# A change to a kernel

A Trainium2 kernel in raw Bass. Each change is traced through the code before it is run; then its result is given, and at the end why.

## The inputs

From the reference program:

~~~python
D_MODEL = 2048
BATCH = 1
SEQ = 256
DEPTH = 2
N_MIXERS = 2
NORM_EPS = 1e-6
ATT_HEADS = 16
ATT_HEAD_DIM = D_MODEL // ATT_HEADS
ATT_WIDTH = ATT_HEADS * ATT_HEAD_DIM
MOBA_BLOCK = 256
MOBA_TOPK = 3
MOBA_QCHUNK = 16
ROPE_THETA = 10000.0
MLSTM_HEADS = 8
MLSTM_V_WIDTH = 2 * D_MODEL
MLSTM_V_DIM = MLSTM_V_WIDTH // MLSTM_HEADS
MLSTM_QK_DIM = MLSTM_V_DIM // 2
MLSTM_QK_WIDTH = MLSTM_HEADS * MLSTM_QK_DIM
MLSTM_CONV = 4
MLSTM_CHUNK = 64
MLSTM_IN_WIDTH = 2 * MLSTM_QK_WIDTH + 3 * MLSTM_V_WIDTH + 2 * MLSTM_HEADS
kernel_name = "hybrid_moba_mlstm_adaln"
_drawn_inputs = setup_inputs
def setup_inputs(seed: int = 0) -> dict:
    key = jax.random.key(seed)
    ks = jax.random.split(key, 16)
    d = D_MODEL
    n_att = (DEPTH + 1) // 2
    n_ml = DEPTH // 2
    nrm = jax.random.normal
    x = nrm(ks[0], (BATCH, SEQ, d), jnp.float32)
    c = nrm(ks[1], (BATCH, d), jnp.float32)
    norm_w = 1.0 + 0.02 * nrm(ks[2], (DEPTH, d), jnp.float32)
    ada_w = nrm(ks[3], (DEPTH, d, 3 * d), jnp.float32) * d ** -0.5
    ada_b = 0.02 * nrm(ks[4], (DEPTH, 3 * d), jnp.float32)
    att_w_in = nrm(ks[5], (n_att, d, 4 * ATT_WIDTH), jnp.float32) * d ** -0.5
    att_q_norm = 1.0 + 0.02 * nrm(ks[6], (n_att, ATT_HEAD_DIM), jnp.float32)
    att_k_norm = 1.0 + 0.02 * nrm(ks[7], (n_att, ATT_HEAD_DIM), jnp.float32)
    att_w_out = nrm(ks[8], (n_att, ATT_WIDTH, d), jnp.float32) * ATT_WIDTH ** -0.5
    mlstm_w_in = nrm(ks[9], (n_ml, d, MLSTM_IN_WIDTH), jnp.float32) * d ** -0.5
    i_bias = 0.1 * nrm(ks[10], (n_ml, MLSTM_HEADS), jnp.float32)
    f_bias = 3.0 + 3.0 * jax.random.uniform(ks[11], (n_ml, MLSTM_HEADS), jnp.float32)
    mlstm_gate_b = jnp.concatenate([i_bias, f_bias], axis=-1)
    mlstm_conv_w = nrm(ks[12], (n_ml, MLSTM_CONV, 2 * MLSTM_QK_WIDTH), jnp.float32) * MLSTM_CONV ** -0.5
    mlstm_norm_w = 1.0 + 0.02 * nrm(ks[13], (n_ml, MLSTM_V_WIDTH), jnp.float32)
    mlstm_w_out = nrm(ks[14], (n_ml, MLSTM_V_WIDTH, d), jnp.float32) * MLSTM_V_WIDTH ** -0.5
    return {"x": x, "c": c, "norm_w": norm_w, "ada_w": ada_w, "ada_b": ada_b,
            "att_w_in": att_w_in, "att_q_norm": att_q_norm, "att_k_norm": att_k_norm,
            "att_w_out": att_w_out, "mlstm_w_in": mlstm_w_in, "mlstm_gate_b": mlstm_gate_b,
            "mlstm_conv_w": mlstm_conv_w, "mlstm_norm_w": mlstm_norm_w, "mlstm_w_out": mlstm_w_out}
def setup_inputs(seed=0):
    import zlib
    import numpy as np
    out = dict(_drawn_inputs(seed))
    spreads = {}
    factors = {'norm_w': 6.063, 'att_q_norm': 8.0, 'att_k_norm': 8.0, 'mlstm_norm_w': 8.0}
    for name, (base, spread) in spreads.items():
        noise = np.random.default_rng([zlib.crc32(name.encode()), seed]).standard_normal(out[name].shape)
        drawn = base * np.exp(spread * noise) if base else spread * noise
        out[name] = __import__('jax').numpy.asarray(drawn.astype(out[name].dtype))
    for name, factor in factors.items():
        out[name] = (out[name] * factor).astype(out[name].dtype)
    return out
~~~

## The kernel

This version passes the check below. Parts that the changes do not touch are left out, as marked.

~~~python
from contextlib import ExitStack
import concourse.bass as bass
from concourse import mybir
ALU = mybir.AluOpType
ACT = mybir.ActivationFunctionType
AX = mybir.AxisListType
F32 = mybir.dt.float32
F32R = mybir.dt.float32r
BF16 = mybir.dt.bfloat16
P = 128
D = 2048
SEQ = 256
NT = SEQ // P
KT = D // P
# ... lines 15 to 19 left out
QK1 = H1 * DK
VW1 = H1 * DV
TAPS = 4
# ... lines 23 to 25 left out
NC = 512
KG = 2
UNIT = KT // KG
BODY = 5 * UNIT
# ... lines 30 to 35 stand in the diff
    return [(u, g, r) for r in places]
BLOCKS0 = [
    [(Q_, 0, 0), (K_, 0, 0)] + unit0(Z_, 0, (0, 1)) + [(Q_, 0, 1)] + unit0(Z_, 1, (0, 1)) + [(K_, 0, 1)]
    + unit0(Z_, 2, (0, 1)) + [(V_, 0, 0), (V_, 0, 1)] + unit0(V_, 1, (0, 1)),
# ... lines 40 to 47 left out
GROUP0 = [0, START, START + 3 * UNIT, START + 7 * UNIT]
LAST0 = GROUP0[G0 - 1] + BODY
def order0():
    out = [g for b in BLOCKS0 for g in b]
    for g in range(1, G0):
        out += [(u, g, r) for u in ((Q_, K_), (Q_, K_, V_), (Q_, K_, V_, Z_))[g - 1] for r in range(UNIT)]
        out += [(O_, g - 1, r) for r in range(UNIT)]
    return out + [(O_, G0 - 1, r) for r in range(UNIT)]
# ... lines 56 to 65 left out
def build(nc, x, c, norm_w, ada_w, ada_b, att_w_in, att_q_norm, att_k_norm, att_w_out,
# ... lines 67 to 71 left out
    ada = [ada_w[l].rearrange("(t p) (s n) -> p t s n", p=P, n=D) for l in range(2)]
# ... lines 73 to 75 left out
    ctx = ExitStack()
    with ctx:
        def sb(name, shape, dt=F32):
            return ctx.enter_context(nc.sbuf_tensor(name, shape, dt))
        raw = sb("raw", [P, LEAD, KG * NC])
        w_hi = sb("w_hi", [P, LEAD, KG * NC], F32R)
# ... lines 82 to 87 stand in the diff
        ada_raw = sb("ada_raw", [P, ADA_SLOTS, 2, NC])
        ada_acc = sb("ada_acc", [P, 2, 2, NC])
        ada_bias = sb("ada_bias", [P, 2, NC])
        gate = sb("gate", [P, D])
        scale_c = sb("scale_c", [P, 2, KT])
        shift_c = sb("shift_c", [P, 2, KT])
# ... lines 94 to 102 left out
        norm_c = sb("norm_c", [P, 2 * KT])
        vnorm_c = sb("vnorm_c", [P, VW1 // P])
        conv_c = sb("conv_c", [P, 2 * QK1 // P, TAPS])
        with ExitStack() as layer0_only:
            rope_a, rope_b = (layer0_only.enter_context(nc.sbuf_tensor(n, [P, 2, NT, HD], F32))
                              for n in ("rope_a", "rope_b"))
        v1_lo = sb("v1_lo", [P, NT, NC], F32R)
# ... lines 110 to 113 left out
        a_dram = nc.dram_tensor("a_scratch", (H1, SEQ), F32, kind="Internal").ap()
        stat = sb("stat", [P, 112])
        with ExitStack() as shared_space:
            work = shared_space.enter_context(nc.sbuf_tensor("work", [P, 9728 + 4 * (SEQ + 3)], F32))
        sb("work_cv", [P, 1024])
        v1_hi = sb("v1_hi", [P, NT, NC], F32R)
        sb("work_gates", [P, 5888 - 2048])
        pT1_hi = sb("pT1_hi", [P, 3 * P], F32R)
        sb("work_decays", [P, 9344 - 6272])
        pT1_lo = sb("pT1_lo", [P, 3 * P], F32R)
        sb("work_rest", [P, 4 * (SEQ + 3)])
        def part(a, n, pat=None, **kw):
# ... lines 126 to 132 stand in the diff
        rows_n = work[0:2 * KT, 9088:9216]
        rows_v = work[0:VW1 // P, 9216:9344]
        h_full = part(4096, 1024, "p (b n) -> p b n", b=2)
        qk_in = part(0, 2048, "p (s t h d) -> p s t h d", s=2, t=NT, h=HG)
        qkT = part(0, 2048, "p (h s t) -> p h s t", h=HG, s=2)
        rot = part(2048, 2048, "p (s t h d) -> p s t h d", s=2, t=NT, h=HG)
        pT0 = part(2048, 1536, "p (h n) -> p h n", h=HG)
        swapped = part(4096, 1024, "p (t h d) -> p t h d", t=NT, h=HG)
        v0 = part(5120, 1024, "p (t n) -> p t n", t=NT)
        p0 = part(7168, 1536, "p (h n) -> p h n", h=HG)
        dump0 = part(7168, 1024, "p (t h d) -> p t h d", t=NT, h=HG)
        y0 = part(8704, 1024, "p (t n) -> p t n", t=NT)
        z_work = part(6144, 1024, "p (t n) -> p t n", t=NT)
        z0 = [z_work, gate[:, 0:NT * NC].rearrange("p (t n) -> p t n", t=NT),
              gate[:, NT * NC:2 * NT * NC].rearrange("p (t n) -> p t n", t=NT), z_work]
        v_pad = part(9728, 1024, "p (t n) -> p t n", t=NT)
        v_of = [v0, v_pad, v0, v0]
        parts = [z0[0], z0[1], z0[2], v_pad]
        xnT = stream[:].rearrange("p t n -> p (t n)").rearrange("p (k s) -> p k s", s=SEQ)
        cv = part(0, 1024, "p (j t) -> p j t", j=4)
        o1 = part(2048, 1024, "p (t n) -> p t n", t=NT)
        z1 = part(3072, 1024, "p (t n) -> p t n", t=NT)
        y1 = part(4096, 1024, "p (t n) -> p t n", t=NT)
        decay = part(5120, 384)
        p1 = part(5504, 384)
        a_bc = part(6272, H1 * 384, "p (h n) -> p h n", h=H1)
        qk_tok = y1
        qk_pad = part(9728, 4 * (SEQ + 3), "p (j t) -> p j t", j=4)
        i_row = work[0:H1, 2048:2304]
        f_row = work[0:H1, 2304:2560]
        e_row = work[0:H1, 2560:2816]
        log_f = work[0:H1, 2816:3072]
        cum_f = work[0:H1, 3072:3328]
        a_row = work[0:H1, 3328:3584]
        m_row = work[0:H1, 3584:3840]
        m_tot = work[0:H1, 3840:4096]
        ident = const[:, C_ID:C_ID + P]
        tri = const[:, C_TRI:C_TRI + SEQ]
# ... lines 171 to 184 left out
        coef1 = stat[:, 92:94]
        neg_m = sb("neg_m", [P, NT, H1])
        floor_m = sb("floor_m", [P, NT, H1])
# ... lines 188 to 193 stand in the diff
        neg_m_flat = neg_m[:].rearrange("p t h -> p (t h)")
        floor_flat = floor_m[:]
        both = [ctx.enter_context(nc.psum_tensor(f"proj{a}", [P, NT, NC], F32)) for a in range(2)]
        mixes = [ctx.enter_context(nc.psum_tensor(f"mix{a}", [P, 2, NC], F32)) for a in range(2)]
        proj = [[both[a][:, t, :] for t in range(NT)] for a in range(2)]
        mix = [mixes[i // 2][:, i % 2, :] for i in range(4)]
        def sem(name):
            return ctx.enter_context(nc.semaphore(name))
        consts_in, rows_in, norms_in, gates_in = (sem(n) for n in (
            "consts_in", "rows_in", "norms_in", "gates_in"))
        x_in, x_again, ones_set, rows_turned = (sem(n) for n in (
            "x_in", "x_again", "ones_set", "rows_turned"))
        cond_ready, rows_out, masks_ready, rope_table = (sem(n) for n in (
            "cond_ready", "rows_out", "masks_ready", "rope_table"))
        pad_zeroed, half_set, hi_ready, lo_ready = (sem(n) for n in (
            "pad_zeroed", "half_set", "hi_ready", "lo_ready"))
        granule_used, ada_tile, ada_bias_in, ada_summed = (sem(n) for n in (
            "granule_used", "ada_tile", "ada_bias_in", "ada_summed"))
        gate_out, mod_out, bias_zeroed, in_evac = (sem(n) for n in (
            "gate_out", "mod_out", "bias_zeroed", "in_evac"))
        out_part, out_evac, xsq_ready, xss_ready = (sem(n) for n in (
            "out_part", "out_evac", "xsq_ready", "xss_ready"))
        xrs_step, xn_act, xn_dve, ht_done = (sem(n) for n in (
            "xrs_step", "xn_act", "xn_dve", "ht_done"))
        h_act, h_ready, rope_part, rope_done = (sem(n) for n in (
            "h_act", "h_ready", "rope_part", "rope_done"))
        qk_rs_step, qkt_done, qkT_ready, s0_done = (sem(n) for n in (
            "qk_rs_step", "qkt_done", "qkT_ready", "s0_done"))
        max_step, p0_ready, inv0_ready, pt0_done = (sem(n) for n in (
            "max_step", "p0_ready", "inv0_ready", "pt0_done"))
        pT0_ready, pv0_done, y_done, yt_done = (sem(n) for n in (
            "pT0_ready", "pv0_done", "y_done", "yt_done"))
        y_hi_ready, y_lo_ready, gate_hi_ready, gate_lo_ready = (sem(n) for n in (
            "y_hi_ready", "y_lo_ready", "gate_hi_ready", "gate_lo_ready"))
        gates_done, g_step, g_act, gate_zeroed = (sem(n) for n in (
            "gates_done", "g_step", "g_act", "gate_zeroed"))
        row_step, a_stored, a_in, bc_masked = (sem(n) for n in (
            "row_step", "a_stored", "a_in", "bc_masked"))
        m_done, mask_step = (sem(n) for n in ("m_done", "mask_step"))
        neg_m_ready, floor_ready, conv_step, qk1_ready = (sem(n) for n in (
            "neg_m_ready", "floor_ready", "conv_step", "qk1_ready"))
        s1_done, d1_ready, p1_ready, den_step = (sem(n) for n in (
            "s1_done", "d1_ready", "p1_ready", "den_step"))
        pt1_done, pT1_ready, pv1_done, sq1_ready = (sem(n) for n in (
            "pt1_done", "pT1_ready", "pv1_done", "sq1_ready"))
        coef_step, y_part, x1_step, x1_chunk = (sem(n) for n in (
            "coef_step", "y_part", "x1_step", "x1_chunk"))
        stored, stream_zeroed, gate_summed = (sem(n) for n in (
            "stored", "stream_zeroed", "gate_summed"))
        xnT_act, z_copied, z_added, z_ready, xsq_dve, h_full_ready, x1_sum = (sem(n) for n in (
            "xnT_act", "z_copied", "z_added", "z_ready", "xsq_dve", "h_full_ready", "x1_sum"))
# ... lines 245 to 253 stand in the diff
        def number(it, c):
            return it * BODY + c
        def two_loads(n):
            later = n - NG0 - HEAD
            return NG0 <= n < NG0 + UNIT or 0 <= later < (H1 - 1) * BODY and later % BODY < UNIT
        def fills(it, c):
# ... lines 260 to 262 left out
            body = range(NG0 + HEAD, NG0 + HEAD + UNIT)
            return it * (BODY // LEAD + sum(n % LEAD == c % LEAD for n in body)) + sum(1 + two_loads(n) for n in same)
        MOD, GATE = 0, 1
        ADA_LATE = 4 * KT
        ADA_GATE0 = ADA_LATE + 4 * KT
        ADA_GATE1 = ADA_GATE0 + 2 * KT
        SUM_AFTER = {10: 1, 21: 2, 36: 3}
        SUM_MOD1 = {70: 4, 87: 5, 95: 6, 110: 7}
        Z_COPIES = ((0, 3), (1, 6), (2, 9), (3, 13))
# ... lines 272 to 278 stand in the diff
            at = {}
            spans = ((-LEAD, 14, KT), (9, 2, 5), (11, 10, 11), (21, 2, 5), (23, 13, 11), (40, 103, 6 * KT))
            n = KT
# ... lines 282 to 312 left out
        def load_raw(sp, it, c, src):
            wait(sp, lo_ready, number(it, c) - LEAD + 1)
            sp.dma_start(raw[:, c % LEAD, :].rearrange("p (t n) -> p t n", t=KG), src
                         ).then_inc(raw_in[c % LEAD], 16)
        def load0(sp, c):
# ... lines 318 to 320 left out
            else:
                load_raw(sp, 0, c, w_in0[:, KG * r:KG * r + KG, u * D + g * NC:u * D + (g + 1) * NC])
        def load_in1(sp, h, it, c, i):
            u, t0 = i // UNIT, KG * (i % UNIT)
            if u == 0:
                wait(sp, lo_ready, number(it, c) - LEAD + 1)
                dst = raw[:, c % LEAD, :].rearrange("p (t j n) -> p t j n", t=KG, j=2)
                for j in range(2):
                    sp.dma_start(dst[:, :, j, :], w_in1[:, t0:t0 + KG, bass.ds(h * DK + j * QK1, DK)]
                                 ).then_inc(raw_in[c % LEAD], 16)
            else:
                load_raw(sp, it, c, w_in1[:, t0:t0 + KG, bass.ds(2 * QK1 + (u - 1) * VW1 + h * DV, NC)])
# ... lines 333 to 338 stand in the diff
            else:
                kind, layer, b = GATE, (n - ADA_GATE0) // (2 * KT), (n - ADA_GATE0) // KT % 2
            cols = [slice(0, 2), slice(b * NC, (b + 1) * NC)] if kind == MOD else \
                [slice(2, 3), slice(b * 2 * NC, (b + 1) * 2 * NC)]
            if n % KT == 0:
# ... lines 344 to 354 stand in the diff
                    load_in1(sp, it + 1, it, NG0 + HEAD + i, i)
                else:
                    load_out(sp, w_out1, it, it, NG0 + HEAD + i, i - HEAD)
                for a in at.get(i - LEAD, []):
                    load_ada(sp, ADA_GATE1 + KT + a)
        def sp_program(sp):
            sp.dma_start(rows_c, c[0].rearrange("(t p) -> t p", p=P)).then_inc(c_in, 16)
            sp.dma_start(const[:], consts[:, 0:C_COS]).then_inc(consts_in, 16)
            sp.dma_start(rows_n, norm_w.rearrange("l (t p) -> (l t) p", p=P)).then_inc(c_in, 16)
# ... lines 364 to 374 stand in the diff
                    load_ada(sp, n)
                if i == 20:
                    sp.dma_start(trig, consts[:, C_COS:C_ALL].rearrange("p (s t d) -> p s t d", s=2, t=NT)
# ... lines 378 to 380 left out
                if i == START:
# ... lines 382 to 385 left out
                    sp.dma_start(gate_w[:], w_in1[:, :, 2 * QK1 + 3 * VW1:]).then_inc(gates_in, 16)
                if i == X_AGAIN:
                    sp.wait_ge(ada_tile, ADA_GATE1)
                    for q in range(CHUNKS):
                        sp.dma_start(ada_raw[:, q], x_v[:, :, q * NC:(q + 1) * NC]).then_inc(x_again, 16)
# ... lines 391 to 401 left out
            for q in range(UNIT):
                load_out(sp, w_out1, H1 - 1, 0, base + q, q)
            for q in range(CHUNKS):
                sp.wait_ge(out_evac, 2 + CHUNKS * (G0 + H1 - 1) + q + 1)
                sp.dma_start(out_v[:, :, q * NC:(q + 1) * NC], stream[:, :, q * NC:(q + 1) * NC]
                             ).then_inc(stored, 16)
            sp.wait_ge(stored, 16 * CHUNKS)
        def hi(act, it, c):
            act.wait_ge(raw_in[c % LEAD], fills(it, c) * 16)
            wait(act, granule_used, number(it, c) - LEAD + 1)
            act.activation(w_hi[:, c % LEAD, :], raw[:, c % LEAD, :], ACT.Copy).then_inc(hi_ready, 1)
        def squares(act, layer, q):
            if layer == 0:
# ... lines 415 to 417 left out
            for t in range(1 if layer and q == CHUNKS - 1 else NT):
                act.activation(xn[:, t, q * NC:(q + 1) * NC], stream[:, t, q * NC:(q + 1) * NC],
                               ACT.Square, scale=float(D) ** -0.5, accum_out=xsq[:, t, q:q + 1]
                               ).then_inc(xsq_ready, 1)
        def norm_act(act, layer):
            act.wait_ge(xrs_step, layer + 1)
            for q in range(CHUNKS):
                if layer == 1 and q > 1:
                    h_make(act, 1, 2 * (q - 2))
                    h_make(act, 1, 2 * (q - 2) + 1)
                act.activation(xn[:, 0, q * NC:(q + 1) * NC], stream[:, 0, q * NC:(q + 1) * NC],
                               ACT.Copy, scale=xrs[:, 0:1]).then_inc(xn_act, 1)
        def turn_bank(layer, q):
            return mix[q % 4] if layer or q < 4 else proj[q // 2 % 2][q % 2]
        def xnT_evac(act, q):
# ... lines 433 to 446 stand in the diff
                act.wait_ge(ht_done, UNIT + q + 1)
            else:
                act.wait_ge(xnT_act, q + 1)
            wait(act, h_ready, UNIT * layer + q - 1)
            for k in range(2):
                kt = 2 * q + k
# ... lines 453 to 459 stand in the diff
                               scale=scale_c[:, layer, kt:kt + 1],
                               bias=shift_c[:, layer, kt:kt + 1]).then_inc(h_act, 1)
        def z_copy(act, j, c):
            act.wait_ge(granule_used, c + 1)
            act.activation(parts[j], mixes[1][:], ACT.Copy).then_inc(z_copied, 1)
# ... lines 465 to 468 left out
        def q_evac(act, g, c):
            wait(act, s0_done, g)
            qk_evac(act, g, 0, c)
        def qk_evac(act, g, u, c):
            act.wait_ge(granule_used, c + 1)
            ps = pair0(u, g, UNIT - 1)
            act.activation(qk_in[:, u].rearrange("p t h d -> p t (h d)"), ps[:], ACT.Copy)
            wait(act, in_evac, in0(g, u) - 1)
# ... lines 477 to 482 left out
        def vz_evac(act, g, u, c, dst, func=ACT.Copy):
            act.wait_ge(granule_used, c + 1)
            act.activation(dst, pair0(u, g, UNIT - 1)[:], func).then_inc(in_evac, 1)
        def copy_evac(act, u, end, dst, func=ACT.Copy):
            act.wait_ge(granule_used, end)
            act.activation(dst, both[u % 2][:], func).then_inc(in_evac, 1)
        def qkT_evac(act, g):
            act.wait_ge(qkt_done, g + 1)
            for i in range(2):
                op = act.activation(qkT[:, 2 * i:2 * i + 2].rearrange("p h s t -> p h (s t)"), mixes[i][:], ACT.Copy)
            op.then_inc(qkT_ready, 1)
        def exp0(act, g):
            act.wait_ge(max_step, 2 * g + 2)
            for h in range(HG):
                for t in range(NT):
                    a, b = (0, P) if t == 0 else (P, 3 * P)
                    i = t * HG + h
                    op = act.activation(p0[:, h, a:b], mix[h][:, a:b], ACT.Exp, scale=q_scale[:, i:i + 1],
                                        bias=neg_max[:, i:i + 1], accum_out=row_sum[:, i:i + 1])
# ... lines 502 to 507 left out
        def y_hi_act(act, n, scales=None, y_hi=y_hi[:]):
# ... lines 509 to 511 left out
            else:
                for f in range(4):
                    op = act.activation(y_hi[:, f, :], mix[2 + f // 2][:, (f % 2) * SEQ:(f % 2 + 1) * SEQ], ACT.Copy,
                                        scale=vnorm_c[:, bass.ds(scales * 4 + f, 1)])
# ... lines 516 to 520 left out
        def qk_copy(act, h, end):
            act.wait_ge(granule_used, end)
            act.activation(qk_tok, both[0][:], ACT.Copy).then_inc(in_evac, 1)
# ... lines 524 to 531 left out
        def decay1(act, h):
# ... lines 533 to 535 left out
            for t in range(NT):
                a, b = (0, P) if t == 0 else (P, 3 * P)
                op = act.activation(decay[:, a:b], a_bc_flat[:, bass.ds(h * 384 + a, b - a)], ACT.Exp,
                                    bias=neg_m_flat[:, bass.ds(h + t * H1, 1)])
            op.then_inc(d1_ready, 1)
        def pT1_evac(act, h):
            act.wait_ge(pt1_done, h + 1)
            act.activation(pT1_hi[:], mix[1][:, 0:3 * P], ACT.Copy).then_inc(pT1_hi_ready, 1)
        def v1_evac(act, h, end):
            act.wait_ge(granule_used, end)
            act.activation(v1_hi[:], both[1][:], ACT.Copy).then_inc(v1_hi_ready, 1)
# ... lines 547 to 570 left out
        def merged(*tables):
            out = {}
            for t in tables:
                for i, tasks in t.items():
# ... lines 575 to 578 left out
        def act_program(act):
            act.wait_ge(consts_in, 16)
            act.activation(mask_b[:], const[:, C_MASK:C_MASK + P], ACT.Copy)
            act.activation(ident_b[:], ident, ACT.Copy).then_inc(masks_ready, 1)
            act.wait_ge(rows_turned, 1)
            act.activation(cond[:], proj[1][0][:, 0:KT], ACT.Silu).then_inc(cond_ready, 1)
            for q in range(CHUNKS):
                squares(act, 0, q)
            norm_act(act, 0)
# ... lines 588 to 595 stand in the diff
                 54: [lambda: exp0(act, 0)], 58: [lambda: pT0_evac(act, 0)], 60: [lambda: z_silu(act)],
                 65: [lambda: y_hi_act(act, 0)], 68: [lambda: gates_hi(act)]},
                *[{GROUP0[g] + 7: [lambda g=g: q_evac(act, g, GROUP0[g] + 7)],
                   GROUP0[g] + 15: [lambda g=g: qk_evac(act, g, 1, GROUP0[g] + 15)],
# ... lines 600 to 611 left out
            for q in range(4, UNIT):
                h_make(act, 1, q)
# ... lines 614 to 628 left out
                act_group1(act, H1 - 1, it, NG0 + HEAD)))
            run(act, hi, 0, NG0 + HEAD + (H1 - 1) * BODY, UNIT - LEAD, {})
        def lo(dve, it, c):
            dve.wait_ge(hi_ready, number(it, c) + 1)
# ... lines 633 to 641 stand in the diff
            else:
                if n >= ADA_GATE1:
                    dve.wait_ge(gate_summed, 2 * ((n - ADA_GATE1) // KT + 1))
                else:
                    wait(dve, ada_summed, n // KT - 1)
                dve.wait_ge(ada_bias_in, (n // KT + 1) * 16)
                other = ada_bias[:].rearrange(flat)
            dve.scalar_tensor_tensor(out=sum_, in0=w, scalar=cond[:, t:t + 1], in1=other,
                                     op0=ALU.mult, op1=ALU.add).then_inc(ada_tile, 1)
        def mod_evac(dve, bank, k, layer, b):
            dve.wait_ge(ada_summed, k + 1)
            at = slice(b * 4 + layer * KT, b * 4 + layer * KT + 4)
            dve.tensor_copy(shift_flat[:, at], mix[bank][:, 0:4])
            dve.scalar_tensor_tensor(out=scale_flat[:, at], in0=mix[bank][:, 4:8], scalar=1.0, in1=norm_c[:, at],
                                     op0=ALU.add, op1=ALU.mult).then_inc(mod_out, 1)
        def z_add(dve, j, c, sem_, value):
            dve.wait_ge(granule_used, c + 1)
            dve.wait_ge(sem_, value)
            dve.tensor_tensor(parts[j], pair0(*ORDER0[c])[:], parts[j], ALU.add).then_inc(z_added, 1)
        def norm_sum(dve, layer):
            dve.wait_ge(xsq_ready, NT * CHUNKS * (layer + 1) - layer)
            if layer:
                dve.wait_ge(xsq_dve, 1)
            dve.wait_ge(half_set, 1)
            dve.tensor_reduce(xss, xsq, AX.X, ALU.add).then_inc(xss_ready, 1)
        def norm_scale(dve, layer):
            dve.wait_ge(xrs_step, layer + 1)
            for q in range(CHUNKS):
                if layer == 1 and q > 1:
                    h_rest(dve, 1, 2 * (q - 2))
                    h_rest(dve, 1, 2 * (q - 2) + 1)
# ... lines 673 to 687 stand in the diff
        def rope_tables(dve):
            dve.wait_ge(norms_in, 48)
            half = HD // 2
            for i in range(2):
                for t in range(NT):
                    dve.tensor_tensor(rope_a[:, i, t, :], trig[:, 0, t, :], qk_norm[:, i, :], ALU.mult)
                    dve.tensor_tensor(rope_b[:, i, t, 0:half], trig[:, 1, t, 0:half], qk_norm[:, i, half:HD], ALU.mult)
                    op = dve.tensor_tensor(rope_b[:, i, t, half:HD], trig[:, 1, t, half:HD], qk_norm[:, i, 0:half],
                                           ALU.mult)
            op.then_inc(rope_table, 1)
        def rope(dve, g, u):
            half = HD // 2
            dve.wait_ge(in_evac, in0(g, u))
            wait(dve, rope_done, 2 * g + u)
            if u == 0:
                wait(dve, pv0_done, g)
            src, dst = qk_in[:, u], rot[:, u]
            a = rope_a[:, u].rearrange("p t (o d) -> p t o d", o=1)
            b = rope_b[:, u].rearrange("p t (o d) -> p t o d", o=1)
            dve.tensor_tensor(dst, src, a.to_broadcast([P, NT, HG, HD]), ALU.mult)
            dve.tensor_tensor(swapped[:, :, :, 0:half], src[:, :, :, half:HD],
                              b[:, :, :, 0:half].to_broadcast([P, NT, HG, half]), ALU.mult)
            op = dve.tensor_tensor(swapped[:, :, :, half:HD], src[:, :, :, 0:half],
                                   b[:, :, :, half:HD].to_broadcast([P, NT, HG, half]), ALU.mult)
            op.then_inc(rope_part, 1)
            dve.wait_ge(rope_part, 3 * g + 1 + u)
            flat = "p t h d -> p (t h d)"
            op = dve.tensor_tensor(dst.rearrange(flat), dst.rearrange(flat), swapped.rearrange(flat), ALU.add)
# ... lines 716 to 723 left out
        def max0(dve, g):
# ... lines 725 to 729 left out
            dve.tensor_scalar(q_scale, qk_rs[:, 0:8], SCALE0, None, ALU.mult).then_inc(max_step, 1)
            dve.wait_ge(max_step, 2 * g + 1)
            dve.scalar_tensor_tensor(out=neg_max, in0=row_max, scalar=-1.0, in1=q_scale,
                                     op0=ALU.mult, op1=ALU.mult).then_inc(max_step, 1)
# ... lines 734 to 751 left out
        def y_lo_dve(dve, n, scales=None, y_hi=y_hi[:], y_lo=y_lo[:]):
# ... lines 753 to 757 left out
            else:
                for f in range(4):
                    src = mix[2 + f // 2][:, (f % 2) * SEQ:(f % 2 + 1) * SEQ]
# ... lines 761 to 765 left out
        def out_evac0(dve, o, q, c):
# ... lines 767 to 769 left out
            dve.tensor_tensor(x_q, pair0(O_, o, 2 * q)[:], x_q, ALU.add).then_inc(out_evac, 1)
        def out_evac1(dve, o, q, end):
            dve.wait_ge(granule_used, end)
            dve.wait_ge(out_evac, o * CHUNKS + (q + 2))
            dve.tensor_tensor(scaled, both[q % 2][:], gate_both(q), ALU.mult).then_inc(out_part, 1)
            dve.wait_ge(out_part, (o - G0) * CHUNKS + (q + 1))
            x_q = stream[:, :, q * NC:(q + 1) * NC]
            dve.tensor_tensor(x_q, scaled, x_q, ALU.add).then_inc(out_evac, 1)
        def x1_base(dve, q):
# ... lines 779 to 782 left out
            dve.tensor_tensor(x_q, x_q, gate_both(q), ALU.mult).then_inc(x1_step, 1)
            dve.wait_ge(x1_step, q + 1)
            dve.tensor_tensor(x_q, x_q, ada_raw[:, q], ALU.add).then_inc(x1_sum, 1)
        def layer0_end(dve, q, c):
# ... lines 787 to 789 left out
            dve.tensor_tensor(last, pair0(O_, G0 - 1, 2 * q)[:], gate_both(q), ALU.mult).then_inc(out_evac, 1)
            dve.wait_ge(out_evac, 2 + CHUNKS * (G0 - 1) + q + 1)
            x_q = stream[:, :, q * NC:(q + 1) * NC]
            dve.tensor_tensor(x_q, last, x_q, ALU.add).then_inc(x1_chunk, 1)
        def square_last(dve):
# ... lines 795 to 797 left out
            dve.scalar_tensor_tensor(out=xn[:, 1, q * NC:(q + 1) * NC], in0=x_t, scalar=1.0 / D, in1=x_t,
                                     op0=ALU.mult, op1=ALU.mult, accum_out=xsq[:, 1, q:q + 1]).then_inc(xsq_dve, 1)
        def conv(dve, h, tap):
            if tap == 0:
                dve.wait_ge(qk_padded, h + 1)
            for j in range(4):
                w = conv_flat[:, bass.ds(h * (2 * TAPS) + ((j // 2) * (QK1 // P) + j % 2) * TAPS + tap, 1)]
                src = qk_pad[:, j, tap:tap + SEQ]
# ... lines 806 to 834 left out
        def pT1_rest(dve, h):
            dve.wait_ge(pT1_hi_ready, h + 1)
            dve.tensor_tensor(pT1_lo[:], mix[1][:, 0:3 * P], pT1_hi[:].bitcast(F32), ALU.subtract).then_inc(pT1_ready, 1)
# ... lines 838 to 869 left out
        def gates_evac(act):
            act.wait_ge(gates_done, 1)
            act.activation(f_row, mix[0][F_ROW:F_ROW + H1, 0:SEQ], ACT.Identity, bias=gate_b[F_ROW:F_ROW + H1, :])
            act.activation(i_row, mix[0][0:H1, 0:SEQ], ACT.Identity, bias=gate_b[0:H1, :]).then_inc(g_act, 1)
        def gates_log(act):
# ... lines 875 to 877 left out
            act.activation(e_row, e_row, ACT.Ln, bias=ones[0:H1, 0:1]).then_inc(g_act, 1)
# ... lines 879 to 885 left out
        def floor_exp(act):
            act.wait_ge(m_done, 1)
            act.activation(neg_m_flat, mix[2][:, 0:16], ACT.Copy, scale=-1.0).then_inc(neg_m_ready, 1)
            act.activation(floor_m[:].rearrange("p t h -> p (t h)"), mix[2][:, 16:32], ACT.Exp, scale=-1.0
                           ).then_inc(floor_ready, 1)
        def gates_a(dve):
            dve.wait_ge(g_act, 1)
            dve.scalar_tensor_tensor(out=e_row, in0=f_row, scalar=-1.0, in1=f_row, op0=ALU.mult, op1=ALU.min
                                     ).then_inc(g_step, 1)
        def gates_rows(dve):
# ... lines 896 to 899 left out
            dve.tensor_tensor_scan(out=cum_f, data0=log_f, data1=log_f, initial=0.0, op0=ALU.add, op1=ALU.min
# ... lines 901 to 907 left out
            dve.tensor_tensor(m_tot, cum_f, m_row, ALU.add).then_inc(row_step, 1)
        def bc_mask(dve):
            dve.wait_ge(a_in, 16)
            below = const[:, C_MASK:C_MASK + P].rearrange("p (o n) -> p o n", o=1).to_broadcast([P, H1, P])
            dve.tensor_tensor(a_bc[:, :, 0:P], a_bc[:, :, P:2 * P], below, ALU.add)
            dve.tensor_tensor(a_bc[:, :, 2 * P:3 * P], a_bc[:, :, 2 * P:3 * P], below, ALU.add).then_inc(bc_masked, 1)
        def dve_group1(dve, h, y_at):
            return merged({9 + tap: [lambda tap=tap: conv(dve, h, tap)] for tap in range(TAPS)},
                          {15: [lambda: p1_out(dve, h), lambda: v1_rest(dve, h)],
# ... lines 917 to 923 stand in the diff
                if n == 8:
                    dve.wait_ge(conv_turned, 1)
                    dve.tensor_copy(vnorm_c[:], proj[0][1][:, 128:160])
                    dve.tensor_copy(conv_flat, proj[0][1][:, 0:P]).then_inc(rows_out, 1)
                if n == 9:
                    norm_sum(dve, 0)
                if n == 11:
# ... lines 931 to 938 stand in the diff
                *[{GROUP0[g] + 8 + (g == 2): [lambda g=g: rope(dve, g, 0)],
                   GROUP0[g] + late0(g) + 16: [lambda g=g: rope(dve, g, 1)],
                   GROUP0[g] + late0(g) + 22: [lambda g=g: max0(dve, g)],
                   GROUP0[g] + late0(g) + 25: [lambda g=g: inv0(dve, g)],
                   GROUP0[g] + late0(g) + 32: [lambda g=g: y0_out(dve, g)]} for g in range(1, G0)],
                {GROUP0[1] + 35: [lambda: y_lo_dve(dve, 1)], GROUP0[2] + 34: [lambda: y_lo_dve(dve, 2)],
# ... lines 945 to 953 stand in the diff
            run(dve, lo, 0, 0, NG0 - LEAD, layer0, -LEAD, sums)
            for q in range(CHUNKS):
                layer0_end(dve, q, LAST0 + 2 * q + 1)
# ... lines 957 to 961 left out
            for q in range(4, UNIT):
                h_rest(dve, 1, q)
# ... lines 964 to 966 left out
            run(dve, lo, 0, NG0, HEAD, merged(
                {8: [lambda: gates_a(dve)], 9: [lambda: gates_rows(dve)], 13: [lambda: bc_mask(dve)]},
                dve_group1(dve, 0, 31),
                {i: [lambda a=a: take_ada(dve, ADA_GATE1 + a) for a in g] for i, g in AT_GATE1[0].items()}))
# ... lines 971 to 973 left out
            run(dve, lo, 0, NG0 + HEAD, BODY, merged(
                {1: [lambda: y_lo_dve(dve, G0, 0)], HEAD: [lambda: dve.wait_ge(gate_out, 2 * CHUNKS)]},
                dve_group1(dve, 1, 32), evacs1(0),
                {i: [lambda a=a: take_ada(dve, ADA_GATE1 + KT + a) for a in g] for i, g in AT_GATE1[1].items()}))
# ... lines 978 to 991 left out
        def gpsimd_program(pool):
# ... lines 993 to 1002 left out
            def norm_power(layer):
                pool.wait_ge(xss_ready, layer + 1)
                pool.tensor_tensor(xrs, xss, neg_half[:, 0:2], ALU.pow).then_inc(xrs_step, 1)
            norm_power(0)
            pool.wait_ge(h_act, KT)
# ... lines 1008 to 1011 left out
            for g in range(G0):
                pool.wait_ge(in_evac, in0(g, 1))
                pool.tensor_tensor(qk_rs, qk_ss, per_hd[:], ALU.mult).then_inc(qk_rs_step, 1)
                pool.wait_ge(qk_rs_step, 3 * g + 1)
                pool.tensor_tensor(qk_rs, qk_rs, eps_c[:], ALU.add).then_inc(qk_rs_step, 1)
# ... lines 1017 to 1019 left out
            pool.memset(qk_pad[:, :, 0:TAPS - 1], 0.0).then_inc(pad_zeroed, 1)
            norm_power(1)
            with pool.Fori(0, H1) as h:
                pool.wait_ge(sq1_ready, h + 1)
                pool.wait_ge(den_step, 3 * h + 3)
                pool.tensor_tensor(t1, inv1, inv1, ALU.mult).then_inc(coef_step, 1)
# ... lines 1026 to 1030 left out
                pool.tensor_tensor(coef1, t1, inv1, ALU.mult).then_inc(coef_step, 1)
# ... lines 1032 to 1037 left out
        def unit_wait(pe, n, u, o):
            wait(pe, in_evac, n - 1)
            if u < 2:
                pe.wait_ge(out_evac, o * CHUNKS + (1 + u))
        def granule0(pe, c):
# ... lines 1043 to 1049 left out
            for k in range(KG):
                kt = KG * r + k
# ... lines 1052 to 1056 left out
        def claim0(pe, c):
            u, g, r = ORDER0[c]
            if c < START:
                pe.wait_ge(h_ready, r + 1)
                for first, sem_, value in ((2, mod_out, 1), (5, z_copied, 1), (8, z_copied, 2), (12, mod_out, 2),
# ... lines 1062 to 1081 left out
        def granule_in(pe, it, c, u, r, banks=None):
            pe.wait_ge(lo_ready, number(it, c) + 1)
            for k in range(KG):
                kt = KG * r + k
# ... lines 1086 to 1108 left out
        def turn_rows(pe):
            pe.wait_ge(consts_in, 16)
            pe.wait_ge(c_in, 32)
            pe.transpose(proj[1][0][:, 0:KT], rows_c, ident[0:KT, 0:KT]).then_inc(rows_turned, 1)
            pe.transpose(proj[0][0][:, 32:64], rows_n, ident[0:32, 0:32]).then_inc(norm_turned, 1)
            pe.wait_ge(rows_in, 32)
            pe.transpose(proj[0][1][:, 128:160], rows_v, ident[0:32, 0:32])
            for j in range(2 * QK1 // P):
                op = pe.transpose(proj[0][1][:, j * TAPS:(j + 1) * TAPS], conv_rows[:, j * P:(j + 1) * P],
                                  ident[0:TAPS, 0:TAPS])
            op.then_inc(conv_turned, 1)
        def turn_x(pe, layer, q):
            pe.wait_ge(xn_act, CHUNKS * layer + q // 2 + 1)
            pe.wait_ge(xn_dve, CHUNKS * layer + q // 2 + 1)
# ... lines 1123 to 1129 stand in the diff
                    op = pe.transpose(turn_bank(layer, q)[:, k * SEQ + t * P:k * SEQ + (t + 1) * P],
                                      xn[:, t, kt * P:(kt + 1) * P], ident)
            op.then_inc(ht_done, 1)
        def mod_sum(pe, bank, k, which):
            pe.wait_ge(ada_tile, k * KT + KT)
            for j in range(8):
                op = pe.matmul(mix[bank][:, j:j + 1], ada_acc[:, which, j // 4, j % 4 * P:(j % 4 + 1) * P],
                               ones[:, 0:1], start=True, stop=True)
            op.then_inc(ada_summed, 1)
        def gate_sum(pe, bank, b):
            first = (ADA_GATE0 if b < CHUNKS else ADA_GATE1) // KT
            pe.wait_ge(ada_tile, (first + b % CHUNKS // 2 + 1) * KT)
            op = pe.matmul(mix[bank][:], ones[:], ada_acc[:, b // 2 % 2, b % 2, :], start=True, stop=True)
            op.then_inc(gate_summed, 1)
        def turn_qk0(pe, g, free, count):
            pe.wait_ge(rope_done, 2 * g + 2)
            wait(pe, y_lo_ready, g)
# ... lines 1147 to 1149 left out
            for h in range(HG):
                for u in range(2):
                    for t in range(NT):
                        op = pe.transpose(mix[h][:, (u * NT + t) * P:(u * NT + t + 1) * P], rot[:, u, t, h, :], ident)
# ... lines 1154 to 1156 left out
        def scores0(pe, g):
            pe.wait_ge(qkT_ready, g + 1)
            for h in range(HG):
                q, k = qkT[:, h, 0, :], qkT[:, h, 1, :]
                pe.matmul(mix[h][:, 0:P], q[:, 0:P], k[:, 0:P], start=True, stop=False)
# ... lines 1162 to 1185 left out
        def turn_y(pe, n, y, mods=None):
            if mods is not None:
                pe.wait_ge(mod_out, mods)
# ... lines 1189 to 1194 left out
        def sum_behind(pe, bank_sem, count, sum_, *args):
# ... lines 1196 to 1237 left out
        def pv1(pe, h):
# ... lines 1239 to 1241 left out
            for i, (bank, t, start, stop) in enumerate(((2, 0, True, True), (3, 0, True, False), (3, 1, False, True))):
                w = slice(i * P, (i + 1) * P)
                op = three(pe, mix[bank][:], pT1_hi[:, w], pT1_lo[:, w], v1_hi[:, t, :], v1_lo[:, t, :], start, stop)
# ... lines 1245 to 1248 left out
        def pe_segment(pe, it, base, group, o, tasks, out_too, before=None):
            for i in range(BODY if out_too else HEAD):
                u, r = i // UNIT, i % UNIT
# ... lines 1252 to 1261 left out
        def pe_program(pe):
# ... lines 1263 to 1265 left out
            pe.wait_ge(masks_ready, 1)
            pe.wait_ge(cond_ready, 1)
            pe.wait_ge(xn_act, CHUNKS)
# ... lines 1269 to 1276 stand in the diff
            layer0 = merged(
                {i: [lambda i=i, k=k: sum_behind(pe, *sum_free[i], mod_sum, 3, k, k % 2)]
                 for i, k in (SUM_AFTER | SUM_MOD1).items()},
                {51: [lambda: turn_qk0(pe, 0, z_added, 6)], 53: [lambda: scores0(pe, 0)],
                 58: [lambda: turn_p0(pe, 0)], 62: [lambda: pv0(pe, 0)], 65: [lambda: turn_y(pe, 0, y0)]},
                *[{GROUP0[g] + late0(g) + 20: [lambda g=g, free_=free_: turn_qk0(pe, g, *free_)],
# ... lines 1283 to 1285 left out
                  for g, free_ in ((1, (mod_out, 5)), (2, (mod_out, 7)), (3, (gate_out, 2)))],
# ... lines 1287 to 1300 left out
            def rest_of_h(i):
                if 0 < i < 5:
                    turn_x(pe, 1, i + 3)
                pe.wait_ge(h_ready, UNIT + i + 1)
# ... lines 1305 to 1374 left out
~~~

## The check

Each version is built for the chip and then run in the instruction-level simulator with its race detector on. The run must end, and the outputs must be finite and agree with the reference within bounds. A version can fail by a data race, a semaphore race, a deadlock, NaN or inf, wrong values, a read of memory that it has not written, or a refusal by the build. The simulator fills memory that was never written with NaN and refuses most reads of bytes that still belong to an earlier tile. The race detector takes semaphore waits and drains, with what follows from them, as order. Queue order serves between TensorE's matmuls and transposes, except in the row-tile case below; on another engine it does not order a compute instruction's write after an earlier compute instruction's read, whatever the distance. It also counts as data races, when nothing orders them, two engines on one PSUM bank and 32-partition quadrant, reads included; two matmuls from different row tiles of one tiling mode into one bank and quadrant; and two Pool instructions in which different Q7 cores both read or both write the same 16 partitions, the cores being counted from each operand's start partition. A wait on an engine's compute instruction covers its earlier compute instructions. Most reads of SBUF or PSUM bytes last written under another tensor's name are refused, padding included.

## Change 1, to the kernel above

~~~diff
--- before.py
+++ after.py
@@ -30,6 +30,7 @@
 HEAD = 4 * UNIT
 LEAD = 5
 ADA_SLOTS = 4
+ADA_START = 8
 CHUNKS = D // NC
 Q_, K_, V_, Z_, O_ = range(5)
 def unit0(u, g, places):
@@ -82,6 +83,8 @@
         w_lo = sb("w_lo", [P, LEAD, KG * NC], F32R)
         h_hi = sb("h_hi", [P, KT, SEQ], F32R)
         h_lo = sb("h_lo", [P, KT, SEQ], F32R)
+        with ExitStack() as opening_only:
+            ada_more = opening_only.enter_context(nc.sbuf_tensor("ada_more", [P, 2, 2, NC], F32))
         y_hi = sb("y_hi", [P, 4, SEQ], F32R)
         y_lo = sb("y_lo", [P, 4, SEQ], F32R)
         stream = sb("stream", [P, NT, D])
@@ -126,7 +129,7 @@
             v = work[:, a:a + n]
             return v.rearrange(pat, **kw) if pat else v
         xn = part(0, 4096, "p (t n) -> p t n", t=NT)
-        conv_rows = work[0:TAPS, 4096:8192]
+        conv_rows = raw[:].rearrange("p l n -> p (l n)")[0:TAPS, 0:2 * QK1]
         qk_norm = part(8192, 256, "p (s d) -> p s d", s=2)
         trig = part(8448, 512, "p (s t d) -> p s t d", s=2, t=NT)
         rows_c = work[0:KT, 8960:9088]
@@ -188,6 +191,8 @@
         a_bc_flat = part(6272, H1 * 384)
         y_hi_last, y_lo_last = h_hi[:, 0:4, :], h_lo[:, 0:4, :]
         scaled = ada_raw[:, 0]
+        ada_slot = [ada_raw[:, i] for i in range(ADA_SLOTS)] + [ada_more[:, i] for i in range(2)] + [
+            part(a, 1024, "p (s n) -> p s n", s=2) for a in (5120, 7168)]
         scale_flat = scale_c[:].rearrange("p l t -> p (l t)")
         shift_flat = shift_c[:].rearrange("p l t -> p (l t)")
         conv_flat = conv_c[:].rearrange("p j k -> p (j k)")
@@ -245,9 +250,8 @@
         qk_turned, qk_padded = (sem(n) for n in ("qk_turned", "qk_padded"))
         v1_hi_ready, pT1_hi_ready = (sem(n) for n in ("v1_hi_ready", "pT1_hi_ready"))
         c_in, conv_turned, norm_turned = (sem(n) for n in ("c_in", "conv_turned", "norm_turned"))
-        norm_out = sem("norm_out")
         raw_in = [ctx.enter_context(nc.semaphore(f"raw_in{i}")) for i in range(LEAD)]
-        ada_in = [ctx.enter_context(nc.semaphore(f"ada_in{i}")) for i in range(ADA_SLOTS)]
+        ada_in = [ctx.enter_context(nc.semaphore(f"ada_in{i}")) for i in range(ADA_START)]
         def wait(eng, sem, value):
             if not isinstance(value, int) or value > 0:
                 eng.wait_ge(sem, value)
@@ -272,7 +276,7 @@
         Z_ADDS = ((0, 17, z_copied, 1), (1, 20, z_copied, 2), (2, 27, z_copied, 3), (3, 32, z_copied, 4),
                   (0, 35, z_added, 1), (0, 47, z_added, 5), (1, 51, z_added, 2), (2, 53, z_added, 3),
                   (3, 55, z_added, 4))
-        X_AFTER = {3: [0, 1], 4: [2], 5: [3]}
+        X_AFTER = {3: [0, 1], 4: [2, 3]}
         X_AGAIN = 147
         SUM_GATE0 = [(129, 3), (130, 2), (148, 3), (149, 2)]
         def takes0():
@@ -333,6 +337,12 @@
         def load_out(sp, w, g, it, c, q):
             t0 = KG * (q % 2)
             load_raw(sp, it, c, w[:, bass.ds(g * 4 + t0, KG), (q // 2) * NC:(q // 2 + 1) * NC])
+        def slot_of(n):
+            return n % (ADA_START if n < ADA_LATE else ADA_SLOTS)
+        def slot_fills(n):
+            if n < ADA_LATE:
+                return n // ADA_START + 1
+            return ADA_LATE // ADA_START + (n - ADA_LATE) // ADA_SLOTS + 1
         def load_ada(sp, n):
             if n < ADA_GATE0:
                 kind, layer, b = MOD, n // ADA_LATE, n % ADA_LATE // KT
@@ -344,11 +354,11 @@
                 wait(sp, ada_tile, n - KT + 1)
                 bias = ada_bias[0:1] if kind == MOD else ada_bias[0:1].rearrange("p s n -> p (s n)")
                 sp.dma_start(bias, ada_rows[layer:layer + 1, cols[0], cols[1]]).then_inc(ada_bias_in, 16)
-            wait(sp, ada_tile, n - ADA_SLOTS + 1)
-            dst = ada_raw[:, n % ADA_SLOTS]
+            wait(sp, ada_tile, n + 1 - (ADA_START if n < ADA_LATE + ADA_SLOTS else ADA_SLOTS))
+            dst = ada_slot[slot_of(n)]
             if kind == GATE:
                 dst = dst.rearrange("p s n -> p (s n)")
-            sp.dma_start(dst, ada[layer][:, n % KT, cols[0], cols[1]]).then_inc(ada_in[n % ADA_SLOTS], 16)
+            sp.dma_start(dst, ada[layer][:, n % KT, cols[0], cols[1]]).then_inc(ada_in[slot_of(n)], 16)
         def sp_group1(sp, it, at={}):
             for i in range(BODY):
                 if i < HEAD:
@@ -364,11 +374,12 @@
             sp.wait_ge(bias_zeroed, 1)
             for n in range(KT):
                 load_ada(sp, n)
-                if n == ADA_SLOTS - 1:
+                if n == 3:
                     sp.dma_start(rows_v, mlstm_norm_w[0].rearrange("(t p) -> t p", p=P)).then_inc(rows_in, 16)
                     sp.dma_start(conv_rows, mlstm_conv_w[0]).then_inc(rows_in, 16)
                 for q in X_AFTER.get(n, []):
                     sp.dma_start(stream[:, :, q * NC:(q + 1) * NC], x_v[:, :, q * NC:(q + 1) * NC]).then_inc(x_in, 16)
+            sp.wait_ge(conv_turned, 1)
             for i in range(-LEAD, NG0 - LEAD):
                 load0(sp, i + LEAD)
                 for n in TAKES0.get(i, []):
@@ -433,14 +444,8 @@
             act.wait_ge(ht_done, q + 1)
             act.activation(xnT[:, 2 * q:2 * q + 2, :].rearrange("p k s -> p (k s)"), turn_bank(0, q)[:], ACT.Copy
                            ).then_inc(xnT_act, 1)
-        def mod_evac0(act, b):
-            act.wait_ge(ada_summed, b + 1)
-            act.activation(shift_c[:, 0, 4 * b:4 * b + 4], mix[3][:, 0:4], ACT.Copy)
-            act.wait_ge(norm_out, 1)
-            for kt in range(4 * b, 4 * b + 4):
-                op = act.activation(scale_c[:, 0, kt:kt + 1], mix[3][:, 4 + kt % 4:5 + kt % 4], ACT.Identity,
-                                    scale=norm_c[:, kt:kt + 1], bias=norm_c[:, kt:kt + 1])
-            op.then_inc(mod_out, 1)
+        def by_both(layer, q):
+            return q % 2 == 1 if layer else q == 0
         def h_make(act, layer, q):
             act.wait_ge(mod_out, q // 2 + 1 if layer == 0 else 2 * CHUNKS)
             if layer:
@@ -453,7 +458,7 @@
                 src = turn_bank(layer, q)[:, k * SEQ:(k + 1) * SEQ] if layer else xnT[:, kt, :]
                 op = act.activation(h_hi[:, kt, :], src, ACT.Identity, scale=scale_c[:, layer, kt:kt + 1],
                                     bias=shift_c[:, layer, kt:kt + 1])
-                if layer and q % 2:
+                if by_both(layer, q):
                     op.then_inc(h_act, 1)
                     continue
                 act.activation(h_full[:, q % 2, k * SEQ:(k + 1) * SEQ], src, ACT.Identity,
@@ -588,8 +593,8 @@
             for q in range(UNIT):
                 xnT_evac(act, q)
             layer0 = merged(
-                {-5: [lambda: mod_evac0(act, 0), lambda: h_make(act, 0, 0)], -4: [lambda: h_make(act, 0, 1)]},
-                {i: [lambda b=b: mod_evac0(act, b), lambda b=b: h_make(act, 0, 2 * b), lambda b=b: h_make(act, 0, 2 * b + 1)]
+                {-5: [lambda: h_make(act, 0, 0)], -4: [lambda: h_make(act, 0, 1)]},
+                {i: [lambda b=b: h_make(act, 0, 2 * b), lambda b=b: h_make(act, 0, 2 * b + 1)]
                  for i, b in SUM_AFTER.items()},
                 {41: [lambda: q_evac(act, 0, 41)], 43: [lambda: qk_evac(act, 0, 1, 43)],
                  45: [lambda: vz_evac(act, 0, V_, 45, v0)], 51: [lambda: qkT_evac(act, 0)],
@@ -633,9 +638,9 @@
             dve.tensor_tensor(w_lo[:, c % LEAD, :], raw[:, c % LEAD, :], w_hi[:, c % LEAD, :].bitcast(F32),
                               ALU.subtract).then_inc(lo_ready, 1)
         def take_ada(dve, n):
-            dve.wait_ge(ada_in[n % ADA_SLOTS], (n // ADA_SLOTS + 1) * 16)
+            dve.wait_ge(ada_in[slot_of(n)], slot_fills(n) * 16)
             t, flat = n % KT, "p s n -> p (s n)"
-            w, sum_ = ada_raw[:, n % ADA_SLOTS].rearrange(flat), ada_acc[:, n // KT % 2].rearrange(flat)
+            w, sum_ = ada_slot[slot_of(n)].rearrange(flat), ada_acc[:, n // KT % 2].rearrange(flat)
             if t:
                 dve.wait_ge(ada_tile, n)
                 other = sum_
@@ -673,15 +678,22 @@
                 dve.tensor_scalar(xn[:, 1, q * NC:(q + 1) * NC], stream[:, 1, q * NC:(q + 1) * NC],
                                   xrs[:, 1:2], None, ALU.mult).then_inc(xn_dve, 1)
         def h_rest(dve, layer, q):
-            dve.wait_ge(h_act, KT * layer + 2 * (q + 1))
-            if layer and q % 2:
+            if by_both(layer, q):
+                if layer:
+                    dve.wait_ge(ht_done, UNIT + q + 1)
+                else:
+                    dve.wait_ge(mod_out, 1)
+                    dve.wait_ge(xnT_act, q + 1)
                 for k in range(2):
                     kt = 2 * q + k
-                    op = dve.tensor_scalar(h_full[:, 1, k * SEQ:(k + 1) * SEQ],
-                                           turn_bank(1, q)[:, k * SEQ:(k + 1) * SEQ],
-                                           scale_c[:, 1, kt:kt + 1], shift_c[:, 1, kt:kt + 1], ALU.mult, ALU.add)
+                    src = turn_bank(1, q)[:, k * SEQ:(k + 1) * SEQ] if layer else xnT[:, kt, :]
+                    if layer:
+                        dve.wait_ge(h_act, KT + 2 * (q + 1))
+                    op = dve.tensor_scalar(h_full[:, q % 2, k * SEQ:(k + 1) * SEQ], src,
+                                           scale_c[:, layer, kt:kt + 1], shift_c[:, layer, kt:kt + 1], ALU.mult, ALU.add)
                 op.then_inc(h_full_ready, 1)
-                dve.wait_ge(h_full_ready, q // 2 + 1)
+                dve.wait_ge(h_full_ready, layer + layer * (q // 2) + 1)
+            dve.wait_ge(h_act, KT * layer + 2 * (q + 1))
             dve.tensor_tensor(h_lo[:, 2 * q:2 * q + 2, :].rearrange("p k t -> p (k t)"), h_full[:, q % 2, :],
                               h_hi[:, 2 * q:2 * q + 2, :].rearrange("p k t -> p (k t)").bitcast(F32),
                               ALU.subtract).then_inc(h_ready, 1)
@@ -917,7 +929,7 @@
                            18: [lambda: pT1_rest(dve, h)], 25: [lambda: y1_part(dve, h)], y_at: [lambda: y1_out(dve, h)]})
         def dve_program(dve):
             dve.wait_ge(norm_turned, 1)
-            dve.tensor_copy(norm_c[:], proj[0][0][:, 32:64]).then_inc(norm_out, 1)
+            dve.tensor_copy(norm_c[:], proj[0][0][:, 32:64])
             dve.wait_ge(cond_ready, 1)
             for n in range(KT):
                 take_ada(dve, n)
@@ -931,8 +943,8 @@
                     norm_scale(dve, 0)
             outs = [GROUP0[g + 1] - UNIT for g in (1, 2)] + [LAST0 - UNIT]
             layer0 = merged(
-                *[{i + 1: [lambda b=b: h_rest(dve, 0, 2 * b)], i + 2: [lambda b=b: h_rest(dve, 0, 2 * b + 1)]}
-                  for i, b in SUM_AFTER.items()],
+                {-5: [lambda: mod_evac(dve, 3, 0, 0, 0), lambda: h_rest(dve, 0, 0)]},
+                {i: [lambda b=b: mod_evac(dve, 3, b, 0, b)] for i, b in SUM_AFTER.items()},
                 {38: [lambda: rope_tables(dve), lambda: dve.wait_ge(rope_table, 1)], 42: [lambda: rope(dve, 0, 0)], 45: [lambda: rope(dve, 0, 1)], 53: [lambda: max0(dve, 0)],
                  56: [lambda: inv0(dve, 0)], 63: [lambda: y0_out(dve, 0)], 65: [lambda: y_lo_dve(dve, 0)],
                  69: [lambda: gates_lo(dve)], 72: [lambda: dve.wait_ge(stream_zeroed, 1)]},
@@ -945,9 +957,11 @@
                  GROUP0[3] + 34: [lambda: y_lo_dve(dve, 3, None, y_hi_last, y_lo_last)]},
                 {i + 1: [lambda k=k: mod_evac(dve, 3, k, 1, k - 4)] for i, k in SUM_MOD1.items()},
                 {i: [lambda n=n: take_ada(dve, n) for n in ns] for i, ns in TAKES0.items()},
-                {-5: [lambda: h_rest(dve, 0, 0)], -4: [lambda: h_rest(dve, 0, 1)]},
+                {-4: [lambda: h_rest(dve, 0, 1)]},
                 {i: [lambda q=q: x1_base(dve, q)] for q, i in enumerate((147, 148, 150, 152))})
             sums = merged(
+                *[{i + 1: [lambda b=b: h_rest(dve, 0, 2 * b)], i + 2: [lambda b=b: h_rest(dve, 0, 2 * b + 1)]}
+                  for i, b in SUM_AFTER.items()],
                 {args[1]: [lambda args=args: z_add(dve, *args)] for args in Z_ADDS},
                 {first + 2 * q + 1: [lambda o=o, q=q, first=first: out_evac0(dve, o, q, first + 2 * q + 1)]
                  for o, first in enumerate(outs) for q in range(CHUNKS)})
@@ -1123,7 +1137,7 @@
             if layer and q >= 4:
                 pe.wait_ge(h_act, KT + 2 * (q - 3))
                 if q % 2:
-                    pe.wait_ge(h_full_ready, (q - 4) // 2 + 1)
+                    pe.wait_ge(h_full_ready, (q - 4) // 2 + 2)
             for k in range(2):
                 for t in range(NT):
                     kt = 2 * q + k
@@ -1269,8 +1283,9 @@
             pe.wait_ge(xn_dve, CHUNKS)
             for q in range(UNIT):
                 turn_x(pe, 0, q)
+            pe.wait_ge(xnT_act, 4)
+            mod_sum(pe, 3, 0, 0)
             pe.wait_ge(xnT_act, UNIT)
-            mod_sum(pe, 3, 0, 0)
             free = [(y_lo_ready, G0 - 1)] * 2 + [(y_lo_ready, G0)] * 2
             sum_free = {10: (z_copied, 3), 21: (z_added, 2), 36: (z_added, 5), 70: (y_lo_ready, 1), 87: (pT0_ready, 2),
                         95: (y_lo_ready, 2), 110: (pT0_ready, 3)}
~~~

### Trace

1. Hunks in order.
- `ADA_START = 8` is new.
- `ada_more` (128 x 2 x 2 x 512 F32) is opened and closed just before `y_hi`, `y_lo`.
- `conv_rows` moves from `work` to `raw`.
- `ada_slot` lists 4 slots of `ada_raw`, 2 of `ada_more`, and `work` 5120..6143 and 7168..8191.
- `norm_out` goes, and `ada_in` grows to 8.
- `X_AFTER` issues x chunk 3 one load earlier.
- `slot_of`, `slot_fills` and the `load_ada` waits are rewritten.
- SP gains `wait_ge(conv_turned, 1)`.
- `mod_evac0` on ACT is replaced by `mod_evac` on DVE.
- `by_both` makes DVE compute `h_full` for layer 0, q=0.
- `h_full_ready` targets rise by one.
- Layer-0 `h_rest` calls move from `layer0` to `sums`.
- PE issues the first `mod_sum` after `xnT_act` 4.

2. Slot arithmetic. For n<64, slot n%8 and fill n//8+1: n=0 gives slot 0 fill 1, n=8 slot 0 fill 2, n=63 slot 7 fill 8. For n=64: slot 0, fill 8+0+1=9, and slot 0 had exactly eight fills (0..56). n=67: slot 3 fill 9; n=68: slot 0 fill 10. The numbers match.

3. Does a load overwrite a slot still being read? n=8 waits `ada_tile` 1 (take 0). n=63 waits 56, and take 55 owned slot 7. n=64 waits 57; slot 0 was last read by take 56. n=67 waits 60, take 59. n=68 waits 65, take 64. Every refill follows its reader, and the reader had waited for the previous fill's full 16, so no two DMAs share one semaphore in flight.

4. Borrowed `work` bytes. `xn` is 0..4095, `h_full` 4096..5119, `z_work` 6144..7167, `qk_norm` from 8192. Slots 6 and 7 touch none of them. Later owners are `v0` (ACT at 45) and `dump0`/`p0` at 7168. The last takes are below n=64. ACT at 36 runs `h_make(act, 0, 6)` with `wait_ge(mod_out, 4)`; `mod_evac` k=3 waits `ada_summed` 4, which PE issues after `ada_tile` 64. The later ACT writes are ordered behind the DVE reads.

5. `ada_more` is 2*2*512*4 = 8192 bytes; `y_hi` and `y_lo` are 4096 each, so the same 8192 bytes are taken again and the total does not grow. Is anything read under a wrong name? `y_hi_act(act, 0)` at 65 writes before `turn_y` reads, after the mod_out chain of step 4. `y_lo` is written behind that. No crossing is visible.

6. `conv_rows` needs 2*QK1 = 4096 columns of 5120 in `raw`, 4 partitions. It is loaded at n==3; PE transposes after `rows_in` 32; SP then waits `conv_turned` 1 before `load0(sp, 0)`. Can SP deadlock? `turn_rows` depends only on `consts_in`, `c_in` and `rows_in`, all issued earlier. The preceding loads up to n=15 need `ada_tile` 8; takes 0..7 need no later SP transfer. The x chunks go out at n=3 and 4, ahead of DVE's `norm_sum` at n==9. There is no cycle.

7. First `mod_sum(pe, 3, 0, 0)` writes mix[3]. `turn_bank(0, q)` uses mix[3] only at q=3; q=4..7 are in proj. `xnT_act` 4 covers ACT's read of mix[3]. The remaining evacuations read other banks. `ada_tile` 16 comes from DVE takes that need no later PE work. Before c=2 (Z into mixes[1]) `claim0` waits `mod_out` 1; at 12 it waits `mod_out` 2. The remaining pairs are in left-out lines.

8. `mod_evac` reads `norm_c`, whose `norm_out` increment is gone. Is that a same-engine read without order? `ada_summed` 1 follows PE's wait on `ada_tile` 16, a later DVE instruction than the copy, so the wait covers it. The slice `b*4 + layer*KT` gives 0..3 up to 12..15. (m+1)*norm equals the former m*norm+norm. PSUM enters as one tensor operand of VectorE, the other is SBUF: legal.

9. q=0 in `h_rest`: waits `mod_out` 1 (its own scale and shift) and `xnT_act` 1, writes `h_full[:, 0]`, increments `h_full_ready` to 1, waits for 1, then waits `h_act` 2. ACT's branch increments `h_act` once per k, so 2 arrives. ACT at q=2 rewrites half 0 after `wait(act, h_ready, 1)`, which the subtraction raises. Both engines only read `xnT`, in SBUF, with no bank rule.

10. Pool waits `h_act` KT and later a `stream_zeroed` count exists; does it order DVE's new read of `xnT`? The 16th `h_act` is ACT's q=7, after `h_ready` 6, which lies behind DVE's q=0. Closed through that chain.

11. Layer 1 counts: q=1,3,5,7 raise `h_full_ready` to 2,3,4,5; the wait value is 1+q//2+1 = 2,3,4,5. PE at q=5 overwrites mix[1], read at q=1, and waits (1)//2+2 = 2; q=7 waits 3. Each PSUM read by DVE still follows `wait_ge(h_act, KT + 2 * (q + 1))`, so ACT and DVE do not meet in the bank, and ACT's own `h_ready` wait orders the rewrite of half 1.

12. Deadlock around the moved evacuation. ACT's `h_make` at i=10 waits `mod_out` 2, DVE produces it at i=10. `run` is left out, but both engines use the same function: tasks before conversion gives `mod_evac` before lo(15); conversion first gives hi(15) before `h_make`. Neither makes a cycle. Needed takes, by the spans: n=31 by i=8, n=47 by i=20, n=63 by i=35, before sums at 10, 21, 36. `sum_free` needs z_copied 3 (i=9), z_added 2 (i=20), z_added 5 (i=35), all earlier steps.

13. `h_rest` now in `sums`, perhaps after lo. At i=12, lo(17) needs granule 12 used; granules 0..13 use r of 0 or 1 only, so h_ready 4 arrives in time. For b=3 the steps are 37 and 38, while Q closes at 41 and K at 43. For b=2, steps 22 and 23; the block list there is left out, which leaves a small doubt should r=5 come at 23.

14. Other takes: `ADA_LATE` and beyond use only `ada_raw`; `scaled` and the x_again loads keep their `ada_tile` guard. Three more semaphores stay below the 256 on the core, of which some are reserved. The x chunk reordering changes no wait and keeps the issue order of the x chunks among themselves.

15. Weighing: the riskiest new access is DVE's read of `xnT` beside Pool's reuse of `stream`, closed by `wait(act, h_ready, UNIT * layer + q - 1)` ahead of the last `h_act`. No fault was found; the residue is the unseen block order and `claim0` waits. The forecast is a pass.

Verdict before the run: it passes the check (chance of passing: 83 in 100).

### Result

The version passed the check. It also gave the right result on a Trainium2 chip.

## Why change 1 passed

A near version failed with a data race:

~~~text
RaceCondition: Single-core race (core 0)
READ(scale_c) without proper synchronization with prior op WRITE(scale_c) which is DVE instruction #27, but this READ is only synchronized with DVE instructions through #24.
Prior Instruction I-3155 : DVE TensorScalarPtr out=[dt.float32@scale_c_set:[[32, 128], [1, 4]]] in=[dt.float32@mix1_set+516:[[1024, 128], [1, 4]], 1, dt.float32@norm_c_set:[[32, 128], [1, 4]]] op0=AluOpType.add reverse0=False op1=AluOpType.mult reverse1=False apply_transpose=False is_tensor_scalar_addr=False is_scalar_tensor_tensor=True is_tensor_tensor_scan=False negate_second_output=False  update:S[mod_out]++1
[cut]
~~~

From that version to this one:

~~~diff
--- before.py
+++ after.py
@@ -683,4 +683,5 @@
                     dve.wait_ge(ht_done, UNIT + q + 1)
                 else:
+                    dve.wait_ge(mod_out, 1)
                     dve.wait_ge(xnT_act, q + 1)
                 for k in range(2):
~~~

The easiest place to break is DVE at step -5, where `mod_evac(dve, 3, 0, 0, 0)` is followed directly by `h_rest(dve, 0, 0)`. The first writes `scale_flat` and `shift_flat`, columns 0..3. The second reads `scale_c[:, layer, kt:kt + 1]` and `shift_c[:, layer, kt:kt + 1]` as pointer scalars for kt 0 and 1.

`dve.wait_ge(mod_out, 1)` keeps this right. `mod_out` is raised by the scale write, and by the check's rule that wait also covers the earlier `tensor_copy` into the shift.

The near version lacked only this line. Its message names the prior write, the `scale_c` operation that updates `mod_out`, as DVE #27, with the read ordered only through #24. It does not print the reader. That is likely the q=0 `tensor_scalar` on DVE, since ACT's `h_make` keeps its own `mod_out` wait. The remaining wait, `xnT_act`, says nothing about `mod_evac`.

The rule is in the check's semaphore ordering. The VectorE page agrees: a same-engine read-after-write of a `[P,1]` scalar operand with no semaphore was measured stale. No DVE instruction is printed between the scale write and the q=0 read, so the near version would likely read stale scales on a chip (not run).

The trace in hindsight. Step 9 decided it: it names "waits `mod_out` 1 (its own scale and shift)" and so closes the dependence that the near version left open. It does not say that queue order on DVE would be insufficient. Step 15 ranks the `xnT` read as riskiest and passes over this one.

Step 1 is false in "Layer-0 `h_rest` calls move from `layer0` to `sums`": the q=0 and q=1 calls stay in `layer0`, at -5 and -4. Step 5 is false in "`y_hi_act(act, 0)` at 65 writes before `turn_y` reads": `turn_y(pe, 0, y0)` is given `y0`, and `y_hi_act` is the evacuation into `y_hi` that comes after it.

The other recounts hold: step 9's `h_act` 2, `h_full_ready` 1 and `h_ready` 1, and step 11's 2, 3, 4, 5.

Steps 7, 12 and 13 rest partly on left-out lines (`claim0`, `run`, the later block list). The result settles their open doubts: no deadlock and no race occurred.

To carry over. When work moves onto the engine that produces its per-partition scale and shift, check for a wait or an explicit drain that covers that producing write before the first read, because VectorE queue order does not make the result visible.
